# Two-layer block: four feed-forward stages, a recurrent-convolution mixer, an attention mixer

A Trainium2 kernel in Tile, and a series of changes to it. Each change is traced through the code, then its result is given.

The kernel runs the stages "0A13C4" on 256 tokens held as two tiles `x`: four feed-forward stages, a recurrent and convolution mixer A, and an attention mixer C. `Stream` loads weights by DMA into four `raw` slots and splits each 1024-column page into `hi` and `lo` tiles, and three matmul passes combine them with split activations such as `xth` and `xtl`. The `hi` and `lo` tiles come from tag `pg` (18 slots) or `w` (10 slots), chosen by `W.mode`; `pg` also holds the mixers' own pages. Small temporaries rotate through `sm` (3 slots) and `sa` (5 slots), and matmul results through the PSUM tags `gu`, `tr` and `acc00` to `acc11`. Tile orders work by data dependences, by the release of slots and, within a tag, by the code order of first writes.

## The inputs

The reference program's inputs, by name, type and shape:

~~~text
x: float32 [1, 256, 1024]
norm_gains: float32 [2, 6, 1024]
ffn_w_gate: float32 [2, 2, 1024, 2816]
ffn_w_up: float32 [2, 2, 1024, 2816]
ffn_w_down: float32 [2, 2, 2816, 1024]
a_w_in: float32 [1, 1024, 2816]
a_shift_mu: float32 [1, 1792]
a_decay_up: float32 [1, 64, 512]
a_decay_base: float32 [1, 512]
a_iclr_up: float32 [1, 64, 512]
a_iclr_base: float32 [1, 512]
a_gate_up: float32 [1, 128, 512]
a_k_k: float32 [1, 512]
a_k_a: float32 [1, 512]
a_r_k: float32 [1, 8, 64]
a_lnx_g: float32 [1, 512]
a_lnx_b: float32 [1, 512]
b_conv_w: float32 [1, 31, 512]
b_conv_b: float32 [1, 512]
b_ln_g: float32 [1, 512]
b_ln_b: float32 [1, 512]
ab_w_out: float32 [1, 1024, 1024]
c_w_in: float32 [1, 1024, 4112]
c_forget_bias: float32 [1, 16]
c_q_norm_g: float32 [1, 64]
c_k_norm_g: float32 [1, 64]
c_w_out: float32 [1, 1024, 1024]
~~~

## The kernel

This version passes the check below. Parts that the changes do not touch are left out, as marked.

~~~python
import numpy as np
import concourse.bass as bass
import concourse.tile as tile
from concourse import mybir
F32 = mybir.dt.float32
F32R = mybir.dt.float32r
BF16 = mybir.dt.bfloat16
AF = mybir.ActivationFunctionType
ALU = mybir.AluOpType
PSUM = bass.MemoryType.PSUM
P = 128
D = 1024
NB = 11
NPAGE = 18
NWEIGHT = 10
NSMALL = {"sm": 3, "sa": 5}
AX = mybir.AxisListType
NORM_EPS = 1e-6
class Stream:
    def __init__(self, kr, raws, ahead):
        self.kr, self.raws, self.ahead = kr, raws, ahead
        self.plan, self.tiles = [], []
        self.where, self.pages = {}, []
        self.turn, self.mode = 0, "mix"
    def add(self, key, ap, cols):
        i = len(self.plan)
        n = ap.shape[1] // 1024
        self.plan.append(ap)
        self.where.setdefault(key, [])
        for g in range(n):
            self.where[key].append(len(self.pages))
            self.pages.append([i, g, cols, None])
    def load(self, n):
        kr = self.kr
        while len(self.tiles) < min(n, len(self.plan)):
            ap = self.plan[len(self.tiles)]
            raw = self.raws.tile([P, 2048], F32, name="raw")
            kr.nc.sync.dma_start(out=raw[:, 0:ap.shape[1]], in_=ap)
            self.tiles.append(raw)
    def page(self, n):
        pg = self.pages[n]
        if pg[3] is None:
            kr = self.kr
            i, g, cols, _ = pg
            self.load(i + 1 + self.ahead)
            raw = self.tiles[i][:, g * 1024:(g + 1) * 1024]
            tag = self.mode
            if tag == "mix":
                self.turn = (self.turn + 1) % (NPAGE + NWEIGHT)
                tag = "w" if self.turn * NWEIGHT % (NPAGE + NWEIGHT) < NWEIGHT else "pg"
            hi, lo = kr.page(F32R, "whi", tag), kr.page(F32R, "wlo", tag)
            kr.split(hi, lo, raw)
            pg[3] = tuple(z.rearrange("p (k f) -> p k f", f=cols) for z in (hi, lo))
        return pg[3]
    def upto(self, key):
        for n in range(max(self.where[key]) + 1):
            self.page(n)
    def get(self, key):
        return [self.page(n) for n in self.where[key]]
class Kernel:
    def __init__(self, tc, a, stages):
        self.tc, self.nc, self.a, self.stages = tc, tc.nc, a, stages
    def split(self, hi, lo, raw):
        self.nc.scalar.copy(out=hi, in_=raw)
        self.nc.vector.tensor_tensor(out=lo, in0=raw, in1=hi.bitcast(F32), op=ALU.subtract)
    def page(self, dtype=F32, name="pg", tag="pg"):
        return self.pg.tile([P, 1024], dtype, name=name, tag=tag, bufs={"pg": NPAGE, "w": NWEIGHT}[tag])
    def bank(self, tag, bufs=1):
        return self.ps.tile([P, 512], F32, name=tag, bufs=bufs)
    def pow_half(self, out, v, n):
        self.nc.gpsimd.tensor_tensor(out=out, in0=v, in1=self.mhalf[:, :n], op=ALU.pow)
    def rstd_row(self, ss, name):
        v = self.s.tile([P, 1], F32, name=name + "v")
        self.nc.vector.tensor_scalar(out=v, in0=ss, scalar1=1.0 / D, scalar2=NORM_EPS, op0=ALU.mult, op1=ALU.add)
        r = self.s.tile([P, 1], F32, name=name + "r")
        self.pow_half(r, v, 1)
        return r
    def post(self, t, acc, gpost, half):
        nc = self.nc
        f = self.s.tile([P, D], F32, name="f", bufs=1)
        junk = self.s.tile([P, D], BF16, name="junk", tag="junk", bufs=1)[:, 0:512]
        ss = self.s.tile([P, 2], F32, name="ss")
# ... lines 83 to 86 left out
        s1 = self.s.tile([P, 1], F32, name="s1")
        nc.vector.tensor_tensor(out=s1, in0=ss[:, 0:1], in1=ss[:, 1:2], op=ALU.add)
        r = self.rstd_row(s1, "post")
        if half != 1.0:
            r2 = self.s.tile([P, 1], F32, name="post2")
# ... lines 92 to 97 left out
    def pre(self, t, j):
        nc = self.nc
        x = self.x[t]
        ts = slice(t * P, (t + 1) * P)
        for h in range(2):
            ps = self.bank("tr", 2)
            for k in range(4):
                nc.tensor.transpose(out=ps[:, k * P:(k + 1) * P], in_=x[:, (4 * h + k) * P:(4 * h + k + 1) * P], identity=self.ident)
            for k in range(4):
                kk = 4 * h + k
                g = self.gain(j, kk)
                nc.scalar.activation(self.xth[:, kk, ts], ps[:, k * P:(k + 1) * P], AF.Copy, scale=g)
                nc.vector.scalar_tensor_tensor(out=self.xtl[:, kk, ts], in0=ps[:, k * P:(k + 1) * P], scalar=g,
                                               in1=self.xth[:, kk, ts].bitcast(F32), op0=ALU.mult, op1=ALU.subtract)
        junk = self.s.tile([P, D], BF16, name="junk2", tag="junk", bufs=1)
        ss = self.s.tile([P, 1], F32, name="ss2")
        nc.scalar.activation(junk, x, AF.Square, accum_out=ss)
        return self.rstd_row(ss, "pre")
    def gain(self, j, k):
        return self.sp[:, 8 * j + k:8 * j + k + 1]
    def gpost(self, j):
        j = "0A13C4".index(str(j))
        g = self.s.tile([P, D], F32, name="gp", bufs=1)
        self.nc.sync.dma_start(out=g, in_=self.a["gpost"][j:j + 1, :].broadcast_to([P, D]))
        return g
    def passes(self, hi, lo, whi, wlo):
        return ((hi, whi), (hi, wlo), (lo, whi))
    def ffn(self, j, rstd, nxt, then):
        self.w.mode = "mix"
        nc, a, W = self.nc, self.a, self.w
        units = [(0, 0), (1, 0), (0, 1), (1, 1)]
        units += [(b, t) for b in range(2, NB - 2) for t in range(2)]
        units += [(NB - 2, 0), (NB - 1, 0), (NB - 2, 1), (NB - 1, 1)]
        out = {}
        H, HT = {}, {}
        accs = [[self.bank(f"acc{t}{c}") for c in range(2)] for t in range(2)]
        gp = self.gpost(j)
        def gu(b, t):
            W.upto(("g", j, b))
            ps = self.bank("gu", 2)
            G = W.get(("g", j, b))
            n = 0
            for k in range(8):
                hi, lo = G[k // 2]
                xh, xl = (z[:, k, t * P:(t + 1) * P] for z in (self.xth, self.xtl))
                for l, r in self.passes(xh, xl, hi, lo):
                    nc.tensor.matmul(ps, lhsT=l, rhs=r[:, k % 2], start=n == 0, stop=n == 23)
                    n += 1
            hs = self.temp([2, 256])
            sl, h = hs[:, 0, :], hs[:, 1, :]
            nc.scalar.activation(sl, ps[:, 0:256], AF.Silu, scale=rstd[t])
            nc.vector.scalar_tensor_tensor(out=h, in0=ps[:, 256:512], scalar=rstd[t], in1=sl, op0=ALU.mult, op1=ALU.mult)
            H[b, t] = h
        def tr(b, t):
            ps = self.bank("tr", 2)
            h = H.pop((b, t))
            for k in range(2):
                nc.tensor.transpose(out=ps[:, k * P:(k + 1) * P], in_=h[:, k * P:(k + 1) * P], identity=self.ident)
            ht = self.temp([2, 256], F32R, "sa")
            hh, hl = ht[:, 0, :], ht[:, 1, :]
            self.split(hh, hl, ps[:, 0:256])
            HT[b, t] = hh, hl
# ... lines 160 to 188 left out
    def temp(self, shape, dtype=F32, tag="sm"):
        n = int(np.prod(shape))
        t = self.hp.tile([P, 512], dtype, name=tag, tag=tag, bufs=NSMALL[tag])
        v = t[:, 0:n]
        if len(shape) > 1:
            v = v.rearrange("p (a b) -> p a b", b=shape[-1])
        return v
    def abank(self):
        self.turn = (self.turn + 1) % 4
        return self.bank(("acc00", "acc01", "acc10", "acc11")[self.turn])
    def xunit(self, key, t):
        ps = self.bank("gu", 2)
        G = self.w.get(key)
        n = 0
        for k in range(8):
            hi, lo = G[k // 2]
            xh, xl = (z[:, k, t * P:(t + 1) * P] for z in (self.xth, self.xtl))
            for l, r in self.passes(xh, xl, hi, lo):
                self.nc.tensor.matmul(ps, lhsT=l, rhs=r[:, k % 2], start=n == 0, stop=n == 23)
                n += 1
        return ps
    def wunit(self, key, groups):
        ps = self.bank("gu", 2)
        G = self.w.get(key)
        for j, g in enumerate(groups):
            n = 0
            for k in range(8):
                kp = 8 // len(G)
                hi, lo = (z[:, k % kp, g * P:(g + 1) * P] for z in G[k // kp])
                xh, xl = self.xth[:, k, :], self.xtl[:, k, :]
                for l, r in ((hi, xh), (lo, xh), (hi, xl)):
                    self.nc.tensor.matmul(ps[:, j * 256:(j + 1) * 256], lhsT=l, rhs=r, start=n == 0, stop=n == 23)
                    n += 1
        return ps[:, 0:256 * len(groups)].rearrange("p (g t) -> p g t", t=256)
    def outproj(self, j, key, y, gp, nxt):
        out = {}
        accs = [[self.bank(f"acc{t}{c}") for c in range(2)] for t in range(2)]
        ks = (4, 5, 6, 7, 0, 1, 2, 3) if key == "ao" else range(8)
        G = [self.w.get((key, k // 4))[k % 4] for k in range(8)]
        for t in range(2):
            for k in ks:
                hi, lo = G[k]
                yh, yl = y(k, t)
                for n, (l, r) in enumerate(self.passes(yh, yl, hi, lo)):
                    for c in range(2):
                        self.nc.tensor.matmul(accs[t][c], lhsT=l, rhs=r[:, 0, c * 512:(c + 1) * 512],
                                              start=k == ks[0] and n == 0, stop=k == ks[7] and n == 2)
            self.post(t, accs[t], gp, 1.0)
            if nxt is not None:
                out[t] = self.pre(t, nxt)
        return out
    def across(self, rstd):
        nc = self.nc
        rb = self.hp.tile([P, 256], F32, name="rb", bufs=1)
        for t in range(2):
            dg = self.temp([P])
            nc.vector.tensor_scalar(out=dg, in0=self.ident, scalar1=rstd[t], scalar2=None, op0=ALU.mult)
            ps = self.bank("tr", 2)
            nc.tensor.matmul(ps[:, 0:P], lhsT=self.ones, rhs=dg, start=True, stop=True)
            nc.scalar.copy(out=rb[:, t * P:(t + 1) * P], in_=ps[:, 0:P])
        return rb
    def mixer_c(self, j, rstd, nxt, then):
# ... lines 251 to 254 left out
        for t in range(2):
            rho2[t] = self.s.tile([P, 1], F32, name=f"rho{t}")
            nc.vector.scalar_tensor_tensor(out=rho2[t], in0=rstd[t], scalar=1.0 / 64, in1=rstd[t], op0=ALU.mult, op1=ALU.mult)
        def norm_unit(name, c, t):
            dst = qt if name == "q" else kt
            if c not in dst:
                dst[c] = self.page().rearrange("p (g t) -> p g t", t=256)
            ps = self.xunit((name, c), t)
            sq = self.temp([8, 64])
            nc.scalar.activation(sq, ps.rearrange("p (h d) -> p h d", d=64), AF.Square)
            ss = self.s.tile([P, 8], F32, name="ss8")
            nc.vector.tensor_reduce(out=ss, in_=sq, axis=AX.X, op=ALU.add)
            v8 = self.s.tile([P, 8], F32, name="v8")
            nc.vector.tensor_scalar(out=v8, in0=ss, scalar1=rho2[t], scalar2=NORM_EPS, op0=ALU.mult, op1=ALU.add)
            r8 = self.s.tile([P, 8], F32, name="r8")
            self.pow_half(r8, v8, 8)
            f8 = self.s.tile([P, 8], F32, name="f8")
            nc.vector.tensor_scalar(out=f8, in0=r8, scalar1=rstd[t], scalar2=0.125 if name == "q" else 1.0, op0=ALU.mult, op1=ALU.mult)
            qn = self.temp([8, 64])
            nc.vector.tensor_tensor(out=qn, in0=ps.rearrange("p (h d) -> p h d", d=64), in1=f8.unsqueeze(2).broadcast_to([P, 8, 64]), op=ALU.mult)
            qn = qn.rearrange("p h d -> p (h d)")
            tp = self.bank("tr", 2)
            for g in range(4):
                nc.tensor.transpose(out=tp[:, g * P:(g + 1) * P], in_=qn[:, g * P:(g + 1) * P], identity=self.ident)
            gain = self.par("qg" if name == "q" else "kg")
            nc.scalar.activation(dst[c][:, :, t * P:(t + 1) * P], tp.rearrange("p (g t) -> p g t", t=P), AF.Copy, scale=gain)
        def v_unit(c, t):
            ps = self.xunit(("v", c), t)
            nc.scalar.activation(v[t][:, c * 512:(c + 1) * 512], ps, AF.Copy, scale=rstd[t])
        def gate_unit(c, h):
            if c not in gt:
                gt[c] = self.page().rearrange("p (g t) -> p g t", t=256)
            ps = self.wunit(("gate", c), (2 * h, 2 * h + 1))
            z = self.temp([2, 256])
            nc.vector.tensor_tensor(out=z, in0=ps, in1=rb.unsqueeze(1).broadcast_to([P, 2, 256]), op=ALU.mult)
            nc.scalar.activation(gt[c][:, 2 * h:2 * h + 2, :], z, AF.Sigmoid)
# ... lines 291 to 321 left out
        SL = ((0, slice(0, P)), (1, slice(P, 384)))
        prob, pts = {}, {}
        def scores(c, g):
            for hh in range(2):
# ... lines 326 to 331 left out
                nm, den, rd = (self.s.tile([P, 2], F32, name=z, bufs=4) for z in ("nm", "den", "rd"))
# ... lines 333 to 341 left out
                prob[h] = p
        def turn(c, g):
            for hh in range(2):
                h = 8 * c + 2 * g + hh
# ... lines 346 to 350 left out
                if hh:
                    nc.scalar.copy(out=pt, in_=tp[:, 0:384])
                else:
                    nc.vector.tensor_copy(out=pt, in_=tp[:, 0:384])
                pts[h] = pt
        def values(c, g):
            po = self.abank()
            for hh in range(2):
                h, b = 8 * c + 2 * g + hh, 64 * hh
                pt = pts.pop(h)
                nc.tensor.matmul(po[b:b + 64, 0:256], lhsT=v[0][:, h * 64:h * 64 + 64], rhs=pt[:, 0:256], start=True, stop=False, skip_group_check=True)
                nc.tensor.matmul(po[b:b + 64, P:256], lhsT=v[1][:, h * 64:h * 64 + 64], rhs=pt[:, 256:384], start=False, stop=True, skip_group_check=True)
            y = self.temp([256])
            nc.vector.tensor_tensor(out=y, in0=po[:, 0:256], in1=gt[c][:, g, :], op=ALU.mult)
            if c == 0 and g == 0:
                y0.extend(self.page(F32R).rearrange("p (g t) -> p g t", t=256) for _ in range(2))
            hi, lo = (z[:, g, :] for z in y0) if c == 0 else (z[:, 4 + g, :] for z in (self.xth, self.xtl))
            self.split(hi, lo, y)
        y0 = []
        cbm = []
        W.upto(("k", 0))
        W.mode = "w"
        norm_unit("q", 0, 0)
        norm_unit("k", 0, 0)
        fraw = self.temp([8, 16])
        nc.sync.dma_start(out=fraw, in_=a["cf"])
        ff = self.temp([2, 128], F32R, "sa")
        fhi, flo = (ff[:, i, :].rearrange("p (k f) -> p k f", f=16) for i in range(2))
        self.split(fhi, flo, fraw)
# ... lines 380 to 383 left out
        v = [self.page(), self.page()]
        W.upto(("v", 0))
        v_unit(0, 0)
        v_unit(0, 1)
        W.upto(("gate", 0))
        gate_unit(0, 0)
        gate_unit(0, 1)
        units = [lambda n=n, t=t: norm_unit(n, 1, t) for n in ("q", "k") for t in range(2)]
        units += [lambda t=t: v_unit(1, t) for t in range(2)] + [lambda h=h: gate_unit(1, h) for h in range(2)]
        keys = ("q", "k", "v", "gate")
        pairs = [(c, g) for c in range(2) for g in range(4)]
        for i in range(len(units)):
            if i % 2 == 0:
                W.upto((keys[i // 2], 1))
            units[i]()
            for n, f in ((i, scores), (i - 1, turn), (i - 2, values)):
                if 0 <= n < 8 and not (n >= 4 and f is values):
                    f(*pairs[n])
        W.upto(("co", 0))
        W.mode = "pg"
        W.upto(("co", 1))
        values(*pairs[4])
        values(*pairs[5])
        for n in (8, 9):
            for m, f in ((n - 1, turn), (n - 2, values)):
                if 6 <= m < 8:
                    f(*pairs[m])
        W.mode = "mix"
        for key in then:
            W.upto(key)
        def y(k, t):
            ts = slice(t * P, (t + 1) * P)
            return tuple(z[:, k, ts] for z in (y0 if k < 4 else (self.xth, self.xtl)))
        return self.outproj(j, "co", y, gp, nxt)
    def mixer_a(self, j, rstd, nxt, then):
        nc, W, a, s = self.nc, self.w, self.a, self.s
        V = nc.vector
        gp = self.gpost(j)
        half = lambda pg: pg.rearrange("p (t f) -> p t f", t=2)
        grp = lambda pg: pg.rearrange("p (g t) -> p g t", t=256)
        par = self.par
        DEC = float(np.exp(-0.5))
        def mm(out, lhsT, rhs, start=True, stop=True):
            nc.tensor.matmul(out, lhsT=lhsT, rhs=rhs, start=start, stop=stop, skip_group_check=True)
        rows = half(self.page())
        nc.sync.dma_start(out=rows[:, 0, :], in_=a["arow"][0:1, :].broadcast_to([P, 512]))
        nc.sync.dma_start(out=rows[:, 1, :], in_=a["arow"][1:2, :].broadcast_to([P, 512]))
        lups = half(self.page())
        nc.sync.dma_start(out=lups, in_=a["alup"])
        selr = s.tile([P, 4, 2], F32, name="selr", bufs=1)
        for g in range(4):
            V.tensor_scalar(out=selr[:, g, :], in0=self.sel, scalar1=par("rk", g), scalar2=None, op0=ALU.mult)
        oka = s.tile([P, 4], F32, name="oka", bufs=1)
        V.tensor_scalar(out=oka, in0=self.sp[:, PAR["ka"]:PAR["ka"] + 4], scalar1=-1.0, scalar2=1.0, op0=ALU.mult, op1=ALU.add)
        vz = [half(self.page()) for _ in range(2)]
        pv, prev = half(self.page()), half(self.page())
        W.upto(("av",))
        nc.gpsimd.memset(prev[0:1, 0, :], 0.0)
        for t in range(2):
            if t:
                rb = self.across(rstd)
            ps = self.xunit(("av",), t)
            nc.scalar.activation(pv[:, t, :], ps, AF.Copy, scale=rstd[t])
            nc.sync.dma_start(out=prev[1:P, t, :], in_=pv[0:P - 1, t, :])
            if t == 0:
                nc.sync.dma_start(out=prev[0:1, 1, :], in_=pv[P - 1:P, 0, :])
        for t in range(2):
            nc.gpsimd.tensor_tensor(out=prev[:, t, :], in0=prev[:, t, :], in1=pv[:, t, :], op=ALU.subtract)
            nc.gpsimd.tensor_tensor(out=prev[:, t, :], in0=prev[:, t, :], in1=rows[:, 0, :], op=ALU.mult)
            for c in range(2):
                cs = slice(64 * c, 64 * c + 64)
                nc.gpsimd.tensor_tensor(out=vz[t][cs, c, :], in0=prev[cs, t, :], in1=pv[cs, t, :], op=ALU.add)
        def shifted(dst, ps, mu):
            n, d = self.temp([2, 256]), self.temp([2, 256])
            V.tensor_tensor(out=n, in0=ps, in1=rb.unsqueeze(1).broadcast_to([P, 2, 256]), op=ALU.mult)
            nc.gpsimd.tensor_tensor(out=d[:, :, 1:256], in0=n[:, :, 0:255], in1=n[:, :, 1:256], op=ALU.subtract)
            nc.gpsimd.tensor_scalar(out=d[:, :, 0:1], in0=n[:, :, 0:1], scalar1=-1.0, scalar2=None, op0=ALU.mult)
            for i in range(2):
                V.scalar_tensor_tensor(out=dst[:, i, :], in0=d[:, i, :], scalar=mu(i), in1=n[:, i, :], op0=ALU.mult, op1=ALU.add)
        W.upto(("alora",))
        W.mode = "w"
        lora = self.temp([2, 256], tag="sa")
        shifted(lora, self.wunit(("alora",), (0, 1)), lambda i: par("mul", i))
        W.upto(("ak",))
        nc.scalar.activation(lora[0:64, 0, :], lora[0:64, 0, :], AF.Tanh)
        nc.scalar.activation(lora[:, 1, :], lora[:, 1, :], AF.Sigmoid)
        sg, ic = grp(self.page()), grp(self.page())
        for dst, b, bias in ((sg, 0, "db"), (ic, 64, "ib")):
            for h in range(2):
                ps = self.abank()
                for i in range(2):
                    g = 2 * h + i
                    mm(ps[:, i * 256:i * 256 + 256], lups[b:b + 64, 0, g * P:(g + 1) * P], lora[b:b + 64, 0, :])
                    nc.scalar.activation(dst[:, g, :], ps[:, i * 256:i * 256 + 256], AF.Sigmoid, bias=par(bias, g))
        gg = half(self.page())
        for t in range(2):
            ps = self.abank()
            mm(ps, lora[:, 1, t * P:(t + 1) * P], lups[:, 1, :])
            nc.scalar.copy(out=gg[:, t, :], in_=ps)
        k, r = grp(self.page()), grp(self.page())
        for h in range(2):
            shifted(k[:, 2 * h:2 * h + 2, :], self.wunit(("ak",), (2 * h, 2 * h + 1)), lambda i: par("muk", 2 * h + i))
        W.upto(("ar",))
        flat = lambda v: v.rearrange("p g t -> p (g t)")
# ... lines 488 to 509 left out
        nn = s.tile([P, 4, 8], F32, name="nn", bufs=1)
# ... lines 511 to 536 left out
        bo = s.tile([P, 16], F32, name="bo", bufs=1)
# ... lines 538 to 564 left out
        for t in range(2):
# ... lines 566 to 568 left out
            for c in range(2 - t):
                cs = slice(64 * c, 64 * c + 64)
                nc.scalar.copy(out=kb[t][cs, c, :], in_=tp[cs])
            for c in range(2 - t):
                tp = self.bank("tr", 2)
                cs = slice(64 - 64 * c, P - 64 * c)
                ch = 2 * t + c
                for g in range(4):
                    mm(tp[cs, g * P:(g + 1) * P], bh[:, g, ch * 64:ch * 64 + 64], self.ident)
                V.tensor_tensor(out=kb[t][cs, c, :].rearrange("p (h d) -> p h d", d=64), in0=tp[cs].rearrange("p (h d) -> p h d", d=64),
                                in1=nn[cs, ch, :].unsqueeze(2).broadcast_to([64, 8, 64]), op=ALU.mult)
        blk = lambda pg: pg.rearrange("p (t h x) -> p t h x", t=2, h=8)
        G, T, WT = blk(self.page()), blk(self.page()), blk(self.page())
        b8 = lambda v: v.unsqueeze(1).broadcast_to([P, 8, 64])
        def each(t, lhsT, rhs):
            ps = self.abank().rearrange("p (h x) -> p h x", x=64)
            for h in range(8):
                for c in range(2):
                    cs = slice(64 * c, 64 * c + 64)
                    mm(ps[cs, h, :], lhsT(cs, h), rhs(cs, h))
            return ps
        for lv in range(6):
            for t in range(2):
                q = lambda cs, h: akb[2 * t + (cs.start == 0)][cs, h, 0:64]
                ps = each(t, q, (lambda cs, h: self.eye64[cs, :]) if lv == 0 else (lambda cs, h: T[cs, t, h, :]))
                V.tensor_tensor(out=WT[:, t], in0=ps, in1=b8(self.low[lv]), op=ALU.mult)
                if lv == 0:
                    for c in range(2):
                        cs = slice(64 - 64 * c, P - 64 * c)
                        V.tensor_tensor(out=G[cs, t], in0=akb[2 * t + c][cs, :, 0:64], in1=b8(self.up1)[cs], op=ALU.mult)
                    V.tensor_tensor(out=G[:, t], in0=G[:, t], in1=b8(self.eye64), op=ALU.add)
                    V.tensor_tensor(out=T[:, t], in0=WT[:, t], in1=b8(self.eye64), op=ALU.add)
                    continue
                pg = each(t, lambda cs, h: WT[cs, t, h, :], lambda cs, h: G[cs, t, h, :])
                if lv < 5:
                    pt = each(t, lambda cs, h: G[cs, t, h, :], lambda cs, h: WT[cs, t, h, :])
                V.tensor_tensor(out=G[:, t], in0=pg, in1=G[:, t], op=ALU.add)
                if lv < 5:
                    V.tensor_tensor(out=T[:, t], in0=pt, in1=T[:, t], op=ALU.add)
        lnb = self.temp([512], tag="sa")
        nc.sync.dma_start(out=lnb, in_=a["arow"][2:3, :].broadcast_to([P, 512]))
        Gg, Wg = gg, half(self.page())
        for t in range(2):
            b = bo[:, t * 8:t * 8 + 8].unsqueeze(2).broadcast_to([P, 8, 64])
            h8 = lambda v: v.rearrange("p (h d) -> p h d", d=64)
            for c in range(2):
                cs = slice(64 * c, 64 * c + 64)
                nc.gpsimd.tensor_tensor(out=h8(Wg[cs, t, :]), in0=h8(vz[t][cs, c, :]), in1=b[cs], op=ALU.mult)
            nc.gpsimd.tensor_tensor(out=Wg[:, t, :], in0=Wg[:, t, :], in1=lnb, op=ALU.add)
            nc.gpsimd.tensor_tensor(out=Wg[:, t, :], in0=Wg[:, t, :], in1=gg[:, t, :], op=ALU.mult)
            nc.gpsimd.tensor_tensor(out=gg[:, t, :], in0=rows[:, 1, :], in1=gg[:, t, :], op=ALU.mult)
        conv = cv
        for d in range(31):
            sh = d
            for g in range(4):
                w = par("cw", g * 31 + 30 - d)
                if d == 0:
                    V.tensor_scalar(out=conv[:, g, :], in0=glu[:, g, :], scalar1=w, scalar2=par("cb", g), op0=ALU.mult, op1=ALU.add)
                else:
                    V.scalar_tensor_tensor(out=conv[:, g, sh:256], in0=glu[:, g, 0:256 - sh], scalar=w, in1=conv[:, g, sh:256], op0=ALU.mult, op1=ALU.add)
        def conv_norm(t):
# ... lines 630 to 632 left out
            st = s.tile([P, 6], F32, name="st")
            V.bn_stats(out=st, in_=tp)
            mv = s.tile([P, 2], F32, name="mv")
            V.bn_aggr(out=mv, in_=st)
            v1 = s.tile([P, 1], F32, name="v1")
            V.tensor_scalar(out=v1, in0=mv[:, 1:2], scalar1=1e-5, scalar2=None, op0=ALU.add)
            r1 = s.tile([P, 1], F32, name="r1")
            self.pow_half(r1, v1, 1)
            xc = self.temp([512])
            V.tensor_scalar(out=xc, in0=tp, scalar1=mv[:, 0:1], scalar2=r1, op0=ALU.subtract, op1=ALU.mult)
            tq = self.bank("tr", 2)
            for g in range(4):
                nc.tensor.transpose(out=tq[:, g * P:(g + 1) * P], in_=xc[:, g * P:(g + 1) * P], identity=self.ident)
            yb = self.temp([4, P])
            for g in range(4):
                nc.scalar.activation(yb[:, g, :], tq[:, g * P:(g + 1) * P], AF.Silu, scale=par("cg", g), bias=par("cn", g))
            ts = slice(t * P, (t + 1) * P)
            self.split(self.xth[:, 4:8, ts], self.xtl[:, 4:8, ts], yb)
        for t in range(2):
            conv_norm(t)
        W.upto(("ao", 1))
        R = half(self.page())
        S = s.tile([P, 4, 64], F32, name="S", bufs=1)
        SB = self.temp([4, P], tag="sa")
        nc.gpsimd.memset(SB, 0.0)
        h8 = lambda v: v.rearrange("p (h d) -> p h d", d=64)
        epg = ep.rearrange("p g (c t) -> p g c t", t=64)
        for ch in range(4):
            t, c = ch // 2, ch % 2
            cs, zs = slice(64 * c, 64 * c + 64), slice(64 - 64 * c, P - 64 * c)
            pa = h8(self.abank())
            for h in range(8):
                mm(pa[zs, h, :], akb[ch][cs, h, 0:64], vz[t][cs, c, h * 64:h * 64 + 64])
            nc.scalar.copy(out=h8(R[zs, t, :]), in_=pa[zs])
        for ch in range(4):
            t, c = ch // 2, ch % 2
            cs, zs = slice(64 * c, 64 * c + 64), slice(64 - 64 * c, P - 64 * c)
            if ch:
                pr = h8(self.abank())
                for g in range(4):
                    mm(pr[zs, 2 * g:2 * g + 2, :], ur[g // 2][:, g % 2, ch, 0, :], SB[:, g, :])
                V.tensor_tensor(out=h8(R[zs, t, :]), in0=pr[zs], in1=h8(R[zs, t, :]), op=ALU.add)
            pz = h8(self.abank())
# ... lines 676 to 684 left out
            if ch < 3:
                pn = self.abank()[:, 0:256].rearrange("p (g x) -> p g x", x=64)
                for h in range(8):
                    b, g = 64 * (h % 2), h // 2
                    mm(pn[b:b + 64, g, :], kb[t][:, c, h * 64:h * 64 + 64], vz[t][:, c, h * 64:h * 64 + 64])
                pc = epg[:, :, ch, 63:64].broadcast_to([P, 4, 64])
                if ch:
                    V.tensor_tensor(out=S, in0=pn, in1=S, op=ALU.add)
                    src = S
                else:
                    src = pn
                for hp in range(2):
                    b = slice(64 * hp, 64 * hp + 64)
                    V.tensor_tensor(out=SB[b, :, 64 * hp:64 * hp + 64], in0=src[b], in1=pc[b], op=ALU.mult)
                V.tensor_tensor(out=S, in0=src, in1=pc, op=ALU.mult)
            for h in range(8):
                mm(py[cs, h, :], akb[ch][:, h, 64:P], vz[t][:, c, h * 64:h * 64 + 64], ch == 0, True)
            if c == 1:
                s8 = s.tile([P, 8], F32, name="s8")
                V.tensor_reduce(out=s8, in_=py, axis=AX.X, op=ALU.add)
                V.tensor_scalar(out=s8, in0=s8, scalar1=1.0 / 64, scalar2=None, op0=ALU.mult)
                b8h = lambda v: v.unsqueeze(2).broadcast_to([P, 8, 64])
                yc = self.temp([8, 64], tag="sa")
                V.tensor_tensor(out=yc, in0=py, in1=b8h(s8), op=ALU.subtract)
                y2 = self.temp([8, 64], tag="sa")
                nc.scalar.activation(y2, yc, AF.Square)
                q8 = s.tile([P, 8], F32, name="q8")
                V.tensor_reduce(out=q8, in_=y2, axis=AX.X, op=ALU.add)
                V.tensor_scalar(out=q8, in0=q8, scalar1=1.0 / 64, scalar2=64e-5, op0=ALU.mult, op1=ALU.add)
                g8 = s.tile([P, 8], F32, name="g8")
                self.pow_half(g8, q8, 8)
                V.tensor_tensor(out=yc, in0=yc, in1=b8h(g8), op=ALU.mult)
                yc = yc.rearrange("p h d -> p (h d)")
                V.tensor_tensor(out=yc, in0=yc, in1=Gg[:, t, :], op=ALU.mult)
                V.tensor_tensor(out=yc, in0=yc, in1=Wg[:, t, :], op=ALU.add)
                tp = self.bank("tr", 2)
                for g in range(4):
                    nc.tensor.transpose(out=tp[:, g * P:(g + 1) * P], in_=yc[:, g * P:(g + 1) * P], identity=self.ident)
                ts = slice(t * P, (t + 1) * P)
                self.split(self.xth[:, 0:4, ts], self.xtl[:, 0:4, ts], tp.rearrange("p (g t) -> p g t", t=P))
        W.mode = "pg"
        W.upto(("ao", 0))
        W.mode = "mix"
        for key in then:
            W.upto(key)
        return self.outproj(j, "ao", lambda k, t: tuple(z[:, k, t * P:(t + 1) * P] for z in (self.xth, self.xtl)), gp, nxt)
    def par(self, name, i=0):
        o = PAR[name] + i
        return self.sp[:, o:o + 1]
    def plan(self, stages):
        W, a = self.w, self.a
        flat = lambda ap: ap.rearrange("p k f -> p (k f)")
        for st in stages:
            if st in "0134":
                j = int(st)
                l, f = j // 3, j % 3
                for n in range(NB + 1):
                    if n < NB:
                        for h in range(2):
                            W.add(("g", j, n), flat(a["wgu"][l, f, n, h]), 512)
                    if n >= 1:
                        W.add(("d", j, n - 1), flat(a["wd"][l, f, n - 1]), 1024)
            if st == "A":
                for i, name in enumerate(("av", "alora", "ak", "ar", "acv", "acg")):
                    if name == "alora":
                        W.add((name,), flat(a["alora"]), 256)
                        continue
                    for h in range(2):
                        W.add((name,), flat(a["ain"][i - (i > 1), h]), 512)
                for h in (2, 3, 0, 1):
                    W.add(("ao", h // 2), flat(a["aout"][h]), 1024)
            if st == "C":
                for c in range(2):
                    for i, name in enumerate(("q", "k", "v", "gate") if c == 0 else ("q", "k", "v", "gate")):
                        for h in range(2):
                            W.add((name, c), flat(a["cin"][2 * i + c, h]), 512)
                for h in range(4):
                    W.add(("co", h // 2), flat(a["cout"][h]), 1024)
    def run(self, out):
        tc, nc, a = self.tc, self.nc, self.a
        self.turn = 0
        with tc.tile_pool(name="c", bufs=1) as c, tc.tile_pool(name="raw", bufs=4) as raw, tc.tile_pool(name="pg", bufs=NPAGE) as pg, \
                tc.tile_pool(name="h", bufs=2) as hp, tc.tile_pool(name="s", bufs=2) as s, tc.tile_pool(name="ps", bufs=1, space=PSUM) as ps:
            self.s, self.ps, self.pg, self.hp = s, ps, pg, hp
            cst = c.tile([P, a["cst"].shape[1]], F32, name="cst")
            self.ident, self.ones, self.causal = (cst[:, i * P:(i + 1) * P] for i in range(3))
            self.tri = cst[:, 3 * P:4 * P]
            self.eye64, self.up1, *self.low = (cst[:, 4 * P + i * 64:4 * P + i * 64 + 64] for i in range(8))
            self.sel = cst[:, 4 * P + 512:4 * P + 514]
            self.zb = c.tile([P, 512], BF16, name="zb")
            nc.gpsimd.memset(self.zb, 0.0)
            self.restart = c.tile([P, 1024], BF16, name="restart")
            nc.gpsimd.memset(self.restart, 1.0)
            nc.gpsimd.memset(self.restart.rearrange("p (n t) -> p n t", t=64)[:, :, 0:1], 0.0)
            self.x = [c.tile([P, D], F32, name=f"x{t}") for t in range(2)]
            W = self.w = Stream(self, raw, 3)
            self.plan(self.stages)
            nc.sync.dma_start(out=self.x[0], in_=a["x"][0:P, :])
            nc.sync.dma_start(out=cst, in_=a["cst"])
            self.sp = c.tile([P, a["sp"].shape[1]], F32, name="sp")
            nc.sync.dma_start(out=self.sp, in_=a["sp"])
            W.load(2)
            self.mhalf = c.tile([P, 16], F32, name="mhalf")
            nc.gpsimd.memset(self.mhalf, -0.5)
            self.zeros = self.zb.bitcast(F32)
            self.xth = c.tile([P, 8, 256], F32R, name="xth")
            self.xtl = c.tile([P, 8, 256], F32R, name="xtl")
            nc.sync.dma_start(out=self.x[1], in_=a["x"][P:2 * P, :])
            order = "0A13C4"
            rstd = {t: self.pre(t, order.index(self.stages[0])) for t in range(2)}
            first = lambda st: {"A": [("av",), ("alora",)], "C": [("q", 0), ("k", 0)]}.get(st) or [("g", int(st), 0), ("g", int(st), 0), ("g", int(st), 0), ("g", int(st), 1)]
            for n, st in enumerate(self.stages):
                nx = self.stages[n + 1] if n + 1 < len(self.stages) else None
                f = getattr(self, {"A": "mixer_a", "C": "mixer_c"}.get(st, "ffn"))
                rstd = f(st if st in "AC" else int(st), rstd, None if nx is None else order.index(nx), [] if nx is None else first(nx))
            for t in range(2):
                nc.sync.dma_start(out=out[t * P:(t + 1) * P, :], in_=self.x[t])
PAR = {}
def layout(i):
    i = {k: np.asarray(v) for k, v in i.items()}
    L = {}
    L["x"] = i["x"].reshape(256, D)
    gu = np.stack([i["ffn_w_gate"], i["ffn_w_up"]], axis=3)
    gu = gu.reshape(2, 2, 2, 4, P, 2, NB, 256)
    L["wgu"] = gu.transpose(0, 1, 6, 2, 4, 3, 5, 7).reshape(2, 2, NB, 2, P, 4, 512)
    rows = lambda w, *lead: w.reshape(*lead, -1, 2, P, D).swapaxes(-3, -2)
    L["wd"] = rows(i["ffn_w_down"], 2, 2)
    cols = lambda w: w.reshape(2, 4, P, -1, 512).transpose(3, 0, 2, 1, 4)
    L["cin"] = cols(i["c_w_in"][0][:, 0:4096])
    L["cf"] = i["c_w_in"][0][:, 4096:].reshape(8, P, 16).transpose(1, 0, 2)
    L["cout"] = rows(i["c_w_out"][0])
    g = i["norm_gains"]
    col = lambda v: v.reshape(-1, P).T
    sp = []
    def put(name, v):
        PAR[name] = sum(z.shape[1] for z in sp)
        sp.append(v)
    put("gains", np.concatenate([col(g[l, j]) for l in range(2) for j in (0, 2, 4)], axis=1))
    put("qg", np.tile(i["c_q_norm_g"][0], 2)[:, None])
    put("kg", np.tile(i["c_k_norm_g"][0], 2)[:, None])
    put("fb", np.tile(i["c_forget_bias"][0], 8)[:, None])
    w = i["a_w_in"][0]
    L["ain"] = cols(np.concatenate([w[:, 1024:1536], w[:, 512:1024], w[:, 0:512], w[:, 1792:]], axis=1))
    L["alora"] = w[:, 1536:1792].reshape(8, P, 256).transpose(1, 0, 2)
    L["aout"] = rows(i["ab_w_out"][0])
    L["alup"] = np.stack([np.concatenate([i["a_decay_up"][0], i["a_iclr_up"][0]]), i["a_gate_up"][0]], axis=1)
    mu = i["a_shift_mu"][0]
    L["arow"] = np.stack([mu[1024:1536], i["a_lnx_g"][0], i["a_lnx_b"][0]])
    for name, v in (("mur", mu[0:512]), ("muk", mu[512:1024]), ("mul", mu[1536:1792]), ("db", i["a_decay_base"][0]), ("ib", i["a_iclr_base"][0]),
                    ("kk", i["a_k_k"][0]), ("ka", i["a_k_a"][0]), ("rk", i["a_r_k"][0].reshape(-1)), ("cb", i["b_conv_b"][0]),
                    ("cg", i["b_ln_g"][0]), ("cn", i["b_ln_b"][0])):
        put(name, col(v))
    put("cw", i["b_conv_w"][0].reshape(31, 4, P).transpose(2, 1, 0).reshape(P, 124))
    L["sp"] = np.concatenate(sp, axis=1)
    L["gpost"] = np.stack([g[l, j] for l in range(2) for j in (1, 3, 5)])
    tt, ss = np.arange(P)[:, None], np.arange(P)[None, :]
    ii, jj = np.arange(P)[:, None] % 64, np.arange(64)[None, :]
    low = [(ii // (2 * n) == jj // (2 * n)) & (ii % (2 * n) >= n) & (jj % (2 * n) < n) for n in (1, 2, 4, 8, 16, 32)]
    up1 = (ii // 2 == jj // 2) & (ii < jj)
    sel = np.arange(P)[:, None] // 64 == np.arange(2)[None, :]
    L["cst"] = np.concatenate([np.eye(P), np.ones((P, P)), np.where(ss <= tt, 0.0, -1e30), ii < jj, ii <= jj, ii == jj, up1, *low, sel],
                              axis=1).astype(np.float32)
    return {k: np.ascontiguousarray(v) for k, v in L.items()}
def body(tc, out, stages="0A13C4", **a):
    Kernel(tc, a, stages).run(out)
def kernel(**inputs):
    import concourse.bacc as bacc
# ... lines 852 to 854 left out
    for name, v in layout(inputs).items():
        arrays[f"in_{name}_dram"] = v
        args[name] = nc.dram_tensor(f"in_{name}_dram", v.shape, mybir.dt.from_np(v.dtype), kind="ExternalInput").ap()
    out = nc.dram_tensor("out_0_dram", (256, D), F32, kind="ExternalOutput").ap()
    with tile.TileContext(nc) as tc:
        body(tc, out, **args)
    r = run_bass_kernel_spmd(nc, [arrays], core_ids=[0])
    return r.results[0]["out_0_dram"].reshape(1, 256, D)
~~~

## The check

Each version is built for the chip and then run in the instruction-level simulator with its race detector on. The run must end, and the outputs must be finite and agree with the reference within bounds. A version can fail by a data race (a PSUM bank conflict among them), a semaphore race, a deadlock, NaN or inf, wrong values, a read of memory that it has not written, or a refusal by the build. The simulator fills memory that was never written with NaN and refuses most reads of bytes that still belong to an earlier tile. Tile gives a tile its slot at its first write; tiles of one tag take their slots in the order in which the code first writes them, while other ready work may be reordered; a deadlock over slots is found when the kernel is built.

## Change 1, to the kernel above

~~~diff
--- before.py
+++ after.py
@@ -428,6 +428,8 @@
         rows = half(self.page())
         nc.sync.dma_start(out=rows[:, 0, :], in_=a["arow"][0:1, :].broadcast_to([P, 512]))
         nc.sync.dma_start(out=rows[:, 1, :], in_=a["arow"][1:2, :].broadcast_to([P, 512]))
+        lnb = self.temp([512])
+        nc.sync.dma_start(out=lnb, in_=a["arow"][2:3, :].broadcast_to([P, 512]))
         lups = half(self.page())
         nc.sync.dma_start(out=lups, in_=a["alup"])
         selr = s.tile([P, 4, 2], F32, name="selr", bufs=1)
@@ -462,7 +464,7 @@
                 V.scalar_tensor_tensor(out=dst[:, i, :], in0=d[:, i, :], scalar=mu(i), in1=n[:, i, :], op0=ALU.mult, op1=ALU.add)
         W.upto(("alora",))
         W.mode = "w"
-        lora = self.temp([2, 256], tag="sa")
+        lora = self.temp([2, 256])
         shifted(lora, self.wunit(("alora",), (0, 1)), lambda i: par("mul", i))
         W.upto(("ak",))
         nc.scalar.activation(lora[0:64, 0, :], lora[0:64, 0, :], AF.Tanh)
@@ -605,8 +607,6 @@
                 V.tensor_tensor(out=G[:, t], in0=pg, in1=G[:, t], op=ALU.add)
                 if lv < 5:
                     V.tensor_tensor(out=T[:, t], in0=pt, in1=T[:, t], op=ALU.add)
-        lnb = self.temp([512], tag="sa")
-        nc.sync.dma_start(out=lnb, in_=a["arow"][2:3, :].broadcast_to([P, 512]))
         Gg, Wg = gg, half(self.page())
         for t in range(2):
             b = bo[:, t * 8:t * 8 + 8].unsqueeze(2).broadcast_to([P, 8, 64])
~~~

The change loads `lnb` near the start of `mixer_a` rather than after the `T` and `G` loop, and takes both `lnb` and `lora` from the `sm` tag in place of `sa`. Two things are to be checked: whether the three `sm` slots hold all tiles live together when `shifted` first writes `lora`, and whether `lnb` keeps its loaded row until the add into `Wg`.

`NSMALL` gives tag `sm` three slots, and a tile takes one at its first write. `lnb` is written by its DMA near the top of `mixer_a` and holds one. In `shifted`, the multiply by `rb` writes `n` and the GpSimd subtract writes `d`: slots two and three. `lora` is first written by `V.scalar_tensor_tensor(out=dst[:, i, :], in0=d[:, i, :], scalar=mu(i), in1=n[:, i, :], op0=ALU.mult, op1=ALU.add)`, which needs a fourth. The same instruction reads `n` and `d`, so neither is released before it runs.

No line overwrites `lnb` before `in1=lnb` in the add into `Wg`, so the row is kept, and the slot with it. `Wg` is a `pg` page behind `sg`, `ic` and `gg`, and tiles of one tag are first written in code order. `sg` is filled from matmuls that read `lora`.

So `lora` waits for one of three slots. `n` and `d` wait for `lora`; `lnb` waits for `Wg`, `Wg` for `sg`, and `sg` for `lora`. No slot is freed, and the build deadlocks.

Verdict: it deadlocks.

Result: the version deadlocked.

~~~text
DeadlockException: Deadlock detected!
Tile gp_3799 (needed by I-3800, InstDMACopy from kernel.py::121) is waiting for a slot of tag 'gp' (without tag= or offset=, a tile's tag is its name) of pool 's' (bufs=1); all of that tag's slots are held by gp_1640.
Tile sm_1735 (needed by I-1790, InstTensorScalarPtr from kernel.py::464) is waiting for a slot of tag 'sm' (without tag= or offset=, a tile's tag is its name) of pool 'h' (bufs=3); all of that tag's slots are held by sm_1645, sm_1785, sm_1786.
Tile gu_2030 (needed by I-2031, InstMatmult from kernel.py::220) is waiting for a slot of tag 'gu' (without tag= or offset=, a tile's tag is its name) of pool 'ps' (bufs=2); all of that tag's slots are held by gu_1845, gu_1901.
[cut]
~~~

## Change 2, to the kernel above

~~~diff
--- before.py
+++ after.py
@@ -653,7 +653,7 @@
         W.upto(("ao", 1))
         R = half(self.page())
         S = s.tile([P, 4, 64], F32, name="S", bufs=1)
-        SB = self.temp([4, P], tag="sa")
+        SB = self.temp([4, P])
         nc.gpsimd.memset(SB, 0.0)
         h8 = lambda v: v.rearrange("p (h d) -> p h d", d=64)
         epg = ep.rearrange("p g (c t) -> p g c t", t=64)
@@ -704,9 +704,9 @@
                 V.tensor_reduce(out=s8, in_=py, axis=AX.X, op=ALU.add)
                 V.tensor_scalar(out=s8, in0=s8, scalar1=1.0 / 64, scalar2=None, op0=ALU.mult)
                 b8h = lambda v: v.unsqueeze(2).broadcast_to([P, 8, 64])
-                yc = self.temp([8, 64], tag="sa")
+                yc = self.temp([8, 64])
                 V.tensor_tensor(out=yc, in0=py, in1=b8h(s8), op=ALU.subtract)
-                y2 = self.temp([8, 64], tag="sa")
+                y2 = self.temp([8, 64])
                 nc.scalar.activation(y2, yc, AF.Square)
                 q8 = s.tile([P, 8], F32, name="q8")
                 V.tensor_reduce(out=q8, in_=y2, axis=AX.X, op=ALU.add)
@@ -722,9 +722,7 @@
                     nc.tensor.transpose(out=tp[:, g * P:(g + 1) * P], in_=yc[:, g * P:(g + 1) * P], identity=self.ident)
                 ts = slice(t * P, (t + 1) * P)
                 self.split(self.xth[:, 0:4, ts], self.xtl[:, 0:4, ts], tp.rearrange("p (g t) -> p g t", t=P))
-        W.mode = "pg"
         W.upto(("ao", 0))
-        W.mode = "mix"
         for key in then:
             W.upto(key)
         return self.outproj(j, "ao", lambda k, t: tuple(z[:, k, t * P:(t + 1) * P] for z in (self.xth, self.xtl)), gp, nxt)
~~~

The change takes `SB`, `yc` and `y2` from the `sm` tag, and drops the `W.mode` assignments around `W.upto(("ao", 0))`. Two things are to be checked: whether the three `sm` slots serve every tile live together in the chunk loop, and whether pages from `("ao", 0)` onward get slots under the mode in force while `outproj` needs the `("ao", 1)` pages.

`SB` is written by `memset` and read by the `pr` matmuls up to `ch` 3, so it keeps one `sm` slot. Before it, `xc` and `yb` of `conv_norm` are freed by transposes and a split that take nothing from `sm`. At `c == 1`, `yc` and `y2` take the other two slots. The reduce into `q8` frees `y2` and the transposes free `yc`, neither needing a new `sm` tile. Three slots suffice.

The mode now stays `w`, ten slots. `("ao", 1)` is four pages of `hi` and `lo`, 8 tiles; `("ao", 0)` is 8 more. `outproj` starts `ks` at 4, and k 4 to 7 read `("ao", 1)` alone. The t = 1 matmuls write `acc10` and `acc11`, so they may run ahead of t = 0's k 0 to 3. After both, 8 slots are free for `("ao", 0)`.

The pages of `then` are read only in the next `ffn`. There 8 tiles serve b = 0, two start `gu(1, 0)`, and `gu(0, 1)`, on the other `gu` bank, frees the 8.

Verdict: it passes the check.

Result: the version passed the check.

## Change 3, to the kernel above

~~~diff
--- before.py
+++ after.py
@@ -428,6 +428,8 @@
         rows = half(self.page())
         nc.sync.dma_start(out=rows[:, 0, :], in_=a["arow"][0:1, :].broadcast_to([P, 512]))
         nc.sync.dma_start(out=rows[:, 1, :], in_=a["arow"][1:2, :].broadcast_to([P, 512]))
+        lnb = self.temp([512])
+        nc.sync.dma_start(out=lnb, in_=a["arow"][2:3, :].broadcast_to([P, 512]))
         lups = half(self.page())
         nc.sync.dma_start(out=lups, in_=a["alup"])
         selr = s.tile([P, 4, 2], F32, name="selr", bufs=1)
@@ -461,8 +463,7 @@
             for i in range(2):
                 V.scalar_tensor_tensor(out=dst[:, i, :], in0=d[:, i, :], scalar=mu(i), in1=n[:, i, :], op0=ALU.mult, op1=ALU.add)
         W.upto(("alora",))
-        W.mode = "w"
-        lora = self.temp([2, 256], tag="sa")
+        lora = self.temp([2, 256])
         shifted(lora, self.wunit(("alora",), (0, 1)), lambda i: par("mul", i))
         W.upto(("ak",))
         nc.scalar.activation(lora[0:64, 0, :], lora[0:64, 0, :], AF.Tanh)
~~~

The change adds an early load of `lnb` into an `sm` tile beside the later load, moves `lora` to `sm`, and removes `W.mode = "w"` from `mixer_a`. Two things are to be checked: whether the three `sm` slots suffice for `lnb`, `lora` and the temporaries of `shifted`, and whether `pg` has slots for the weight pages sent there together with `mixer_a`'s own live pages.

The early `lnb` is written by its DMA, and `lnb = self.temp([512], tag="sa")` binds the name again before `in1=lnb` reads it. The first tile has no reader, so its slot frees when the DMA lands. `n`, `d` and `lora` fill three slots; `sm` holds.

`W.mode` stays `mix`, so a page goes to `w` only if `self.turn * NWEIGHT % (NPAGE + NWEIGHT) < NWEIGHT`. Stage 0 turned 66 pages, `av` to `acg` 22. The four of `("ao", 1)` get turns 5 to 8, remainders 22, 4, 14 and 24: three pairs, 6 tiles, go to `pg`. The chunk loop still reads two `vz`, `gg`, `Wg`, four `akb` (8 × 128 columns), two `kb` (2 × 512), two `ur` and `ep`: at least 13 page-sized tiles. 13 + 6 exceeds 18, so the third pair waits.

`R` is a later `pg` tile, so its first write waits behind that pair. The four `pa` hold all four `abank` banks, read only by the copy into `R`. So `pr`, `pn` and `outproj` get no bank, the held tiles stay held, and the build deadlocks.

Verdict: it deadlocks.

Result: the version deadlocked.

~~~text
DeadlockException: Deadlock detected!
Tile gp_3801 (needed by I-3802, InstDMACopy from kernel.py::121) is waiting for a slot of tag 'gp' (without tag= or offset=, a tile's tag is its name) of pool 's' (bufs=1); all of that tag's slots are held by gp_1640.
Tile raw_3541 (needed by I-3542, InstDMACopy from kernel.py::38) is waiting for a slot of tag 'raw' (without tag= or offset=, a tile's tag is its name) of pool 'raw' (bufs=4); all of that tag's slots are held by raw_2279, raw_2289, raw_3288, raw_3298.
Tile whi_3304 (needed by I-3306, InstTensorCopy from kernel.py::64) is waiting for a slot of tag 'pg' of pool 'pg' (bufs=18); all of that tag's slots are held by pg_1656, pg_1657, pg_1836, pg_1982, pg_1985, pg_1986, pg_2405, pg_2406, pg_2407, pg_2408, pg_2409, pg_2410, pg_2546, pg_3099, whi_3290, whi_3300, wlo_3291, wlo_3301.
[cut]
~~~

## Change 4, on top of change 2

~~~diff
--- before.py
+++ after.py
@@ -428,6 +428,8 @@
         rows = half(self.page())
         nc.sync.dma_start(out=rows[:, 0, :], in_=a["arow"][0:1, :].broadcast_to([P, 512]))
         nc.sync.dma_start(out=rows[:, 1, :], in_=a["arow"][1:2, :].broadcast_to([P, 512]))
+        lnb = self.temp([512])
+        nc.sync.dma_start(out=lnb, in_=a["arow"][2:3, :].broadcast_to([P, 512]))
         lups = half(self.page())
         nc.sync.dma_start(out=lups, in_=a["alup"])
         selr = s.tile([P, 4, 2], F32, name="selr", bufs=1)
@@ -462,7 +464,7 @@
                 V.scalar_tensor_tensor(out=dst[:, i, :], in0=d[:, i, :], scalar=mu(i), in1=n[:, i, :], op0=ALU.mult, op1=ALU.add)
         W.upto(("alora",))
         W.mode = "w"
-        lora = self.temp([2, 256], tag="sa")
+        lora = self.temp([2, 256])
         shifted(lora, self.wunit(("alora",), (0, 1)), lambda i: par("mul", i))
         W.upto(("ak",))
         nc.scalar.activation(lora[0:64, 0, :], lora[0:64, 0, :], AF.Tanh)
@@ -605,8 +607,6 @@
                 V.tensor_tensor(out=G[:, t], in0=pg, in1=G[:, t], op=ALU.add)
                 if lv < 5:
                     V.tensor_tensor(out=T[:, t], in0=pt, in1=T[:, t], op=ALU.add)
-        lnb = self.temp([512], tag="sa")
-        nc.sync.dma_start(out=lnb, in_=a["arow"][2:3, :].broadcast_to([P, 512]))
         Gg, Wg = gg, half(self.page())
         for t in range(2):
             b = bo[:, t * 8:t * 8 + 8].unsqueeze(2).broadcast_to([P, 8, 64])
@@ -722,7 +722,9 @@
                     nc.tensor.transpose(out=tp[:, g * P:(g + 1) * P], in_=yc[:, g * P:(g + 1) * P], identity=self.ident)
                 ts = slice(t * P, (t + 1) * P)
                 self.split(self.xth[:, 0:4, ts], self.xtl[:, 0:4, ts], tp.rearrange("p (g t) -> p g t", t=P))
+        W.mode = "pg"
         W.upto(("ao", 0))
+        W.mode = "mix"
         for key in then:
             W.upto(key)
         return self.outproj(j, "ao", lambda k, t: tuple(z[:, k, t * P:(t + 1) * P] for z in (self.xth, self.xtl)), gp, nxt)
@@ -784,7 +786,8 @@
             W.load(2)
             self.mhalf = c.tile([P, 16], F32, name="mhalf")
             nc.gpsimd.memset(self.mhalf, -0.5)
-            self.zeros = self.zb.bitcast(F32)
+            self.zeros = c.tile([P, 256], F32, name="zeros")
+            nc.gpsimd.memset(self.zeros, 0.0)
             self.xth = c.tile([P, 8, 256], F32R, name="xth")
             self.xtl = c.tile([P, 8, 256], F32R, name="xtl")
             nc.sync.dma_start(out=self.x[1], in_=a["x"][P:2 * P, :])
~~~

The change moves the `lnb` load to the start of `mixer_a`, puts `lnb` and `lora` in `sm`, sets `W.mode` around `("ao", 0)`, and gives `self.zeros` its own zeroed tile. Two things are to be checked: whether `pg` has slots for the `("ao", 0)` pages ahead of `outproj`, and whether the three `sm` slots hold all tiles live when `shifted` first writes `lora`.

`W.mode = "pg"` stands before `W.upto(("ao", 0))`, whose four pages make 8 tiles for 18 slots. The chunk loop's uses of `vz`, `kb`, `akb`, `R`, `gg` and `Wg` come earlier in the code and read no `("ao", 0)` page, so those pages are released without it. `("ao", 1)` sits in `w` with 8 of ten. This place holds, and `self.zeros` is set by its own memset.

In `sm`, with three slots, the first writes run `lnb` (its DMA), the two `dg` of `across`, which its matmuls free, then `n` and `d` inside `shifted`. The next is `lora`, as `out=dst[:, i, :]` of the `scalar_tensor_tensor` that takes `d` as `in0` and `n` as `in1`. That is a fourth tile while three are held, and `n` and `d` are released only after this very instruction.

`lnb` is released after `in1=lnb` in the add into `Wg`. `Wg` follows `sg` in tag `pg`, whose tiles are first written in code order, and `sg` is computed from matmuls on `lora`. So `lora` waits for `lnb`, `lnb` for `Wg`, `Wg` for `sg`, `sg` for `lora`: a deadlock with all three slots held.

Verdict: it deadlocks.

Result: the version deadlocked.

~~~text
DeadlockException: Deadlock detected!
Tile gp_3801 (needed by I-3802, InstDMACopy from kernel.py::121) is waiting for a slot of tag 'gp' (without tag= or offset=, a tile's tag is its name) of pool 's' (bufs=1); all of that tag's slots are held by gp_1642.
Tile sm_1737 (needed by I-1792, InstTensorScalarPtr from kernel.py::464) is waiting for a slot of tag 'sm' (without tag= or offset=, a tile's tag is its name) of pool 'h' (bufs=3); all of that tag's slots are held by sm_1647, sm_1787, sm_1788.
Tile gu_2032 (needed by I-2033, InstMatmult from kernel.py::220) is waiting for a slot of tag 'gu' (without tag= or offset=, a tile's tag is its name) of pool 'ps' (bufs=2); all of that tag's slots are held by gu_1847, gu_1903.
[cut]
~~~

## Change 5, to the kernel above

~~~diff
--- before.py
+++ after.py
@@ -587,23 +587,15 @@
                     cs = slice(64 * c, 64 * c + 64)
                     mm(ps[cs, h, :], lhsT(cs, h), rhs(cs, h))
             return ps
-        for lv in range(6):
-            for t in range(2):
-                q = lambda cs, h: akb[2 * t + (cs.start == 0)][cs, h, 0:64]
-                ps = each(t, q, (lambda cs, h: self.eye64[cs, :]) if lv == 0 else (lambda cs, h: T[cs, t, h, :]))
-                V.tensor_tensor(out=WT[:, t], in0=ps, in1=b8(self.low[lv]), op=ALU.mult)
-                if lv == 0:
-                    for c in range(2):
-                        cs = slice(64 - 64 * c, P - 64 * c)
-                        V.tensor_tensor(out=G[cs, t], in0=akb[2 * t + c][cs, :, 0:64], in1=b8(self.up1)[cs], op=ALU.mult)
-                    V.tensor_tensor(out=G[:, t], in0=G[:, t], in1=b8(self.eye64), op=ALU.add)
-                    V.tensor_tensor(out=T[:, t], in0=WT[:, t], in1=b8(self.eye64), op=ALU.add)
-                    continue
+        for t in range(2):
+            for n, low in ((16, self.low[0]), (32, self.low[1])):
+                ps = each(t, lambda cs, h: akb[2 * t + (cs.start == 0)][cs, h, 0:64], lambda cs, h: T[cs, t, h, :])
+                V.tensor_tensor(out=WT[:, t], in0=ps, in1=b8(low), op=ALU.mult)
                 pg = each(t, lambda cs, h: WT[cs, t, h, :], lambda cs, h: G[cs, t, h, :])
-                if lv < 5:
+                if n == 16:
                     pt = each(t, lambda cs, h: G[cs, t, h, :], lambda cs, h: WT[cs, t, h, :])
                 V.tensor_tensor(out=G[:, t], in0=pg, in1=G[:, t], op=ALU.add)
-                if lv < 5:
+                if n == 16:
                     V.tensor_tensor(out=T[:, t], in0=pt, in1=T[:, t], op=ALU.add)
         lnb = self.temp([512], tag="sa")
         nc.sync.dma_start(out=lnb, in_=a["arow"][2:3, :].broadcast_to([P, 512]))
~~~

The change replaces the six-level loop over `lv` in `mixer_a` with two levels per `t`, labelled 16 and 32, which update `G`, `T` and `WT`. Two things are to be checked: whether `self.low[0]` and `self.low[1]` hold the masks for those block sizes, and whether `G` and `T` hold the inverses of the 16-blocks before `each` first reads them.

`layout` builds `low` for `n in (1, 2, 4, 8, 16, 32)`, and `run` slices six 64-column blocks into `self.low` in that order. `self.low[0]` is therefore the mask for 1 and `self.low[1]` the mask for 2, while the loop labels them 16 and 32. These masks would give wrong inverses.

`G, T, WT = blk(self.page()), blk(self.page()), blk(self.page())` only names the pages. The removed `lv == 0` branch held the first writes of `G` and `T`. Now the first work is `each` with `T[cs, t, h, :]` as `rhs`, and the only write of `T`, `V.tensor_tensor(out=T[:, t], in0=pt, in1=T[:, t], op=ALU.add)`, comes later and reads `T` itself. Stage 0 alone passed 66 pages of two tiles through the 28 slots, so the `pg` bytes have belonged to earlier pages.

The matmul thus reads bytes of `T` that nothing wrote and that still belong to an earlier page. `G` has the same fault, but its first read needs `WT`, and `WT` and the mask both need this `ps`; `T` is met first. On a chip, stale page data would enter the sums.

Verdict: it reads memory that it has not written, or goes out of bounds.

Result: the version read memory that it had not written, or went out of bounds.

~~~text
RuntimeError: Attempt to read data for sbuf tensor pg_2545 (id: 359) accessed memory that's potentially conflicting with
  - pg_1977 (line 67, 
~~~

## Change 6, on top of change 2

~~~diff
--- before.py
+++ after.py
@@ -21,7 +21,7 @@
         self.kr, self.raws, self.ahead = kr, raws, ahead
         self.plan, self.tiles = [], []
         self.where, self.pages = {}, []
-        self.turn, self.mode = 0, "mix"
+        self.turn = 0
     def add(self, key, ap, cols):
         i = len(self.plan)
         n = ap.shape[1] // 1024
@@ -44,8 +44,8 @@
             i, g, cols, _ = pg
             self.load(i + 1 + self.ahead)
             raw = self.tiles[i][:, g * 1024:(g + 1) * 1024]
-            tag = self.mode
-            if tag == "mix":
+            tag = "w"
+            if kr.anywhere:
                 self.turn = (self.turn + 1) % (NPAGE + NWEIGHT)
                 tag = "w" if self.turn * NWEIGHT % (NPAGE + NWEIGHT) < NWEIGHT else "pg"
             hi, lo = kr.page(F32R, "whi", tag), kr.page(F32R, "wlo", tag)
@@ -123,7 +123,6 @@
     def passes(self, hi, lo, whi, wlo):
         return ((hi, whi), (hi, wlo), (lo, whi))
     def ffn(self, j, rstd, nxt, then):
-        self.w.mode = "mix"
         nc, a, W = self.nc, self.a, self.w
         units = [(0, 0), (1, 0), (0, 1), (1, 1)]
         units += [(b, t) for b in range(2, NB - 2) for t in range(2)]
@@ -369,7 +368,6 @@
         y0 = []
         cbm = []
         W.upto(("k", 0))
-        W.mode = "w"
         norm_unit("q", 0, 0)
         norm_unit("k", 0, 0)
         fraw = self.temp([8, 16])
@@ -399,8 +397,6 @@
             for n, f in ((i, scores), (i - 1, turn), (i - 2, values)):
                 if 0 <= n < 8 and not (n >= 4 and f is values):
                     f(*pairs[n])
-        W.upto(("co", 0))
-        W.mode = "pg"
         W.upto(("co", 1))
         values(*pairs[4])
         values(*pairs[5])
@@ -408,7 +404,6 @@
             for m, f in ((n - 1, turn), (n - 2, values)):
                 if 6 <= m < 8:
                     f(*pairs[m])
-        W.mode = "mix"
         for key in then:
             W.upto(key)
         def y(k, t):
@@ -428,6 +423,8 @@
         rows = half(self.page())
         nc.sync.dma_start(out=rows[:, 0, :], in_=a["arow"][0:1, :].broadcast_to([P, 512]))
         nc.sync.dma_start(out=rows[:, 1, :], in_=a["arow"][1:2, :].broadcast_to([P, 512]))
+        lnb = self.temp([512])
+        nc.sync.dma_start(out=lnb, in_=a["arow"][2:3, :].broadcast_to([P, 512]))
         lups = half(self.page())
         nc.sync.dma_start(out=lups, in_=a["alup"])
         selr = s.tile([P, 4, 2], F32, name="selr", bufs=1)
@@ -461,8 +458,7 @@
             for i in range(2):
                 V.scalar_tensor_tensor(out=dst[:, i, :], in0=d[:, i, :], scalar=mu(i), in1=n[:, i, :], op0=ALU.mult, op1=ALU.add)
         W.upto(("alora",))
-        W.mode = "w"
-        lora = self.temp([2, 256], tag="sa")
+        lora = self.temp([2, 256])
         shifted(lora, self.wunit(("alora",), (0, 1)), lambda i: par("mul", i))
         W.upto(("ak",))
         nc.scalar.activation(lora[0:64, 0, :], lora[0:64, 0, :], AF.Tanh)
@@ -777,6 +773,7 @@
             self.x = [c.tile([P, D], F32, name=f"x{t}") for t in range(2)]
             W = self.w = Stream(self, raw, 3)
             self.plan(self.stages)
+            self.anywhere = True
             nc.sync.dma_start(out=self.x[0], in_=a["x"][0:P, :])
             nc.sync.dma_start(out=cst, in_=a["cst"])
             self.sp = c.tile([P, a["sp"].shape[1]], F32, name="sp")
@@ -784,7 +781,8 @@
             W.load(2)
             self.mhalf = c.tile([P, 16], F32, name="mhalf")
             nc.gpsimd.memset(self.mhalf, -0.5)
-            self.zeros = self.zb.bitcast(F32)
+            self.zeros = c.tile([P, 256], F32, name="zeros")
+            nc.gpsimd.memset(self.zeros, 0.0)
             self.xth = c.tile([P, 8, 256], F32R, name="xth")
             self.xtl = c.tile([P, 8, 256], F32R, name="xtl")
             nc.sync.dma_start(out=self.x[1], in_=a["x"][P:2 * P, :])
@@ -793,6 +791,7 @@
             first = lambda st: {"A": [("av",), ("alora",)], "C": [("q", 0), ("k", 0)]}.get(st) or [("g", int(st), 0), ("g", int(st), 0), ("g", int(st), 0), ("g", int(st), 1)]
             for n, st in enumerate(self.stages):
                 nx = self.stages[n + 1] if n + 1 < len(self.stages) else None
+                self.anywhere = st not in "AC"
                 f = getattr(self, {"A": "mixer_a", "C": "mixer_c"}.get(st, "ffn"))
                 rstd = f(st if st in "AC" else int(st), rstd, None if nx is None else order.index(nx), [] if nx is None else first(nx))
             for t in range(2):
~~~

The change replaces `W.mode` with the per-stage flag `self.anywhere`, adds an early `lnb` load in `sm`, moves `lora` to `sm`, and gives `self.zeros` its own tile. Two things are to be checked: whether the ten `w` slots can serve all pages requested inside `mixer_a` and `mixer_c`, both `outproj` halves included, and whether the three `sm` slots suffice where `shifted` writes `lora`.

With `self.anywhere` false in A and C, `page` always picks `w`, ten slots. A projection key such as `ak`, `v` or `gate` has four pages, 8 tiles, read by two successive units and then free. The two halves of `ao`, and of `co`, make 16 tiles. `outproj` starts with the half prepared first: `ks` begins at 4 for `ao`, at 0 for `co`. The first four k of both t read only those 8 tiles and write the separate banks `acc00` to `acc11`, so t = 1's may run ahead of t = 0's later k. That frees 8 slots for the other half. `values` takes no `w` tile. Pages of `then` are read only in the next `ffn`: 8 serve b = 0, two start `gu(1, 0)`, and `gu(0, 1)` frees the 8.

The early `lnb` in `sm` has its DMA as only access, since the name is bound to an `sa` tile before the add reads it. Its slot frees when the DMA lands, and `n`, `d` and `lora` fill the three. `self.zeros` is set by its own memset.

Verdict: it passes the check.

Result: the version passed the check.
